# A change to a kernel

A Trainium2 kernel in raw Bass. Each change is traced through the code before it is run; then its result is given, and at the end why.

## The inputs

From the reference program:

~~~python
D_MODEL = 1024
BATCH = 1
SEQ = 128
DEPTH = 2
DEC_BATCH = 1
DEC_SEQ = 512
PAST_LEN = 128
GRID_W = 64
HEAD_DIM = 64
ATT_HEADS = 8
ATT_KV = 2
ATT_GROUP = ATT_HEADS // ATT_KV
WIN_HEADS = 8
WIN_KV = 2
WIN_GROUP = WIN_HEADS // WIN_KV
WINDOW = 128
Q_BLOCK = 128
ML_HEADS = 4
ML_DK = 64
ML_DV = 128
ML_CHUNK = 128
BRANCH_W = 512
N_BRANCH = 3
ROPE_THETA = 10000.0
AXIS_DIM = HEAD_DIM // 2
LN_EPS = 1e-6
RMS_EPS = 1e-6
F32 = jnp.float32
SPLIT_SIZES = (
    ATT_HEADS * HEAD_DIM, ATT_KV * HEAD_DIM, ATT_KV * HEAD_DIM, BRANCH_W,
    ML_HEADS * ML_DK, ML_HEADS * ML_DK, ML_HEADS * ML_DV, ML_HEADS * ML_DV,
    4 * ML_HEADS, BRANCH_W,
    WIN_HEADS * HEAD_DIM, WIN_KV * HEAD_DIM, WIN_KV * HEAD_DIM, BRANCH_W,
    N_BRANCH * D_MODEL,
)
N_IN = sum(SPLIT_SIZES)
kernel_name = 'hybrid_diffusion_prefix_trunk'
_drawn_inputs = setup_inputs
def setup_inputs(seed: int = 0) -> dict:
    key = jax.random.key(seed)
    ks = jax.random.split(key, 21)
    D = D_MODEL
    beta = (8.0 * DEPTH) ** -0.25
    def nrm(k, shape, scale=1.0):
        return jax.random.normal(k, shape, F32) * scale
    gate_bias_base = jnp.array([0.0, 3.0, 0.0, 3.0], F32)[None, :, None]
    return {
        'x_prompt': nrm(ks[0], (BATCH, SEQ, D)),
        'x_sample': nrm(ks[1], (DEC_BATCH, DEC_SEQ, D)),
        'cache_attn_k': nrm(ks[2], (DEC_BATCH, DEPTH, ATT_KV, PAST_LEN, HEAD_DIM)),
        'cache_attn_v': nrm(ks[3], (DEC_BATCH, DEPTH, ATT_KV, PAST_LEN, HEAD_DIM)),
        'cache_win_k': nrm(ks[4], (DEC_BATCH, DEPTH, WIN_KV, PAST_LEN, HEAD_DIM)),
        'cache_win_v': nrm(ks[5], (DEC_BATCH, DEPTH, WIN_KV, PAST_LEN, HEAD_DIM)),
        'state_mlstm_C': nrm(ks[6], (DEC_BATCH, DEPTH, 2, ML_HEADS, ML_DV, ML_DK), 0.1),
        'state_mlstm_n': nrm(ks[7], (DEC_BATCH, DEPTH, 2, ML_HEADS, ML_DK), 0.3),
        'state_mlstm_m': nrm(ks[8], (DEC_BATCH, DEPTH, 2, ML_HEADS)),
        'c': nrm(ks[9], (DEC_BATCH, D)),
        'c_ctx': nrm(ks[10], (D,)),
        'w_mod': nrm(ks[11], (DEPTH, D, 3 * D), 0.5 * D ** -0.5),
        'b_mod': nrm(ks[12], (DEPTH, 3 * D), 0.02),
        'w_in': nrm(ks[13], (DEPTH, D, N_IN), D ** -0.5),
        'qk_gain': 1.0 + nrm(ks[14], (DEPTH, 2, HEAD_DIM), 0.02),
        'sink_logit': nrm(ks[15], (DEPTH, WIN_KV, WIN_GROUP), 0.5),
        'mlstm_gate_bias': gate_bias_base + nrm(ks[16], (DEPTH, 4, ML_HEADS), 0.1),
        'w_branch': nrm(ks[17], (DEPTH, N_BRANCH, BRANCH_W, D), BRANCH_W ** -0.5),
        'w_out': nrm(ks[18], (DEPTH, D, D), beta * D ** -0.5),
        'ln_gain': 1.0 + nrm(ks[19], (DEPTH, D), 0.02),
        'ln_bias': nrm(ks[20], (DEPTH, D), 0.02),
    }
def setup_inputs(seed=0):
    import zlib
    import numpy as np
    out = dict(_drawn_inputs(seed))
    spreads = {}
    factors = {'cache_attn_k': 8.0,
     'cache_attn_v': 8.0,
     'cache_win_k': 8.0,
     'cache_win_v': 8.0,
     'state_mlstm_C': 8.0,
     'state_mlstm_n': 7.556,
     'state_mlstm_m': 7.739,
     'qk_gain': 2.736,
     'sink_logit': 64.0}
    for name, (base, spread) in spreads.items():
        noise = np.random.default_rng([zlib.crc32(name.encode()), seed]).standard_normal(out[name].shape)
        drawn = base * np.exp(spread * noise) if base else spread * noise
        out[name] = jnp.asarray(drawn.astype(out[name].dtype))
    for name, factor in factors.items():
        out[name] = (out[name] * factor).astype(out[name].dtype)
    return out
~~~

## The kernel

This version passes the check below. Parts that the changes do not touch are left out, as marked.

~~~python
from contextlib import ExitStack
import concourse.bass as bass
from concourse import mybir
F32 = mybir.dt.float32
F32R = mybir.dt.float32r
BF16 = mybir.dt.bfloat16
ALU = mybir.AluOpType
ACT = mybir.ActivationFunctionType
AX = mybir.AxisListType
P = 128
DEPTH = 2
D = 1024
KD = D // P
LT = 4
T = LT + 1
TOK = T * P
# ... lines 17 to 31 left out
BRANCH = {"A": 0, "B": 1, "C": 2}
MERGE_ORDER = ("A", "C", "B")
CHUNKS = [(0, 0), (1, 3), (0, 1), (1, 2), (0, 2), (1, 1), (0, 3), (1, 0), (0, LT), (1, LT)]
ROW0 = (0, 32)
GR = 36
# ... lines 37 to 51 left out
PV_AFTER = {"A": PT_AFTER + 4, "C": PT_AFTER + 5}
# ... lines 53 to 63 left out
class Pieces:
    def __init__(self):
# ... lines 66 to 68 left out
        self.last = {}
# ... lines 70 to 75 left out
        self.before = {}
        self.holder = {}
        self.turn = 0
    def add(self, layer, key, matrix, blocks, *columns, slots=None, of=None, by_act=False, last=T - 1):
        self.first[layer, key] = len(self.items)
        self.chunk[key] = blocks // 2
        for i, k in enumerate(range(0, blocks, 2)):
            p = len(self.items)
            same = [q for q in range(p) if (self.items[q][0] == "mod") == (matrix == "mod")]
            self.inner.append(sum(q not in self.last for q in same) if matrix != "mod" else len(same))
# ... lines 86 to 99 left out
        if matrix != "mod":
            self.last[len(self.items) - 1] = (layer, (*key, last))
class PsumPlan:
    def __init__(self):
        self.count = [0] * 8
        self.last = [None] * 8
# ... lines 106 to 108 left out
    def take(self, key, *banks):
        key = (self.layer, key)
        before = sorted({self.last[b] for b in banks if self.last[b]})
        lead = banks[0]
        self.count[lead] += 1
        for b in banks:
            self.last[b] = (lead, self.count[lead])
        self.use[key] = (lead, self.count[lead], before)
    def roll(self, key):
        self.take(key, self.rolling % 8)
        self.rolling += 1
    def roll_pair(self, key):
        self.rolling += self.rolling % 8 == 7
        self.take(key, self.rolling % 8, self.rolling % 8 + 1)
# ... lines 123 to 127 left out
KV_SLOTS = ("T1", "T2", "A1", "A2")
Q_SLOTS = ("M1", "M2", "w0", "w1")
Z_SLOTS = ("T1", "T2", "w0", "w1")
Z_STEPS = [(c, i) for two in ((0, 1), (2, 3)) for part in ((0, 1), (2, 3)) for c in two for i in part]
Z_BANKS = (0, 2, 0, 6)
def z_turns(l, br):
    if (l, br) == (1, "A"):
        return {3: ("qT", 0, 4), 5: ("qT", 1, 6), 8: ("kT", 0, 4), 9: ("kT", 1, 5), 10: ("kT", 2, 2),
                11: ("kT", 3, 3), 12: ("kT", 4, 2), 13: ("kT", 5, 3), 14: ("qT", 2, 4), 15: ("qT", 3, 4)}
    return {2: ("kT", 0, 4), 3: ("kT", 1, 5), 4: ("kT", 2, 6), 5: ("kT", 3, 7), 6: ("kT", 4, 4),
            7: ("kT", 5, 5), 8: ("qT", 0, 4), 10: ("qT", 1, 2), 13: ("qT", 2, 2), 15: ("qT", 3, 4)}
OUT_FIRST = (0, 1, 2)
def out_calls(l):
    if l == 0:
        return [(hf, OUT_FIRST) for hf in range(2)] + [(hf, (3, 4)) for hf in range(2)]
    return [(hf, OUT_FIRST) for hf in range(2)] + [(hf, (t,)) for t in (3, 4) for hf in range(2)]
def plan_program():
    pieces, psum = Pieces(), PsumPlan()
    for l in range(DEPTH):
        psum.layer = l
        plan_layer(l, pieces, psum)
    return pieces, psum
def late_modulation(l, psum, s):
    n = s - MOD_FROM
    if n >= 0 and n % 4 == 0 and n // 4 < len(LATE_CHUNKS[l]):
        psum.take(("gmod", n // 4), 6 + n // 4 % 2)
    n = s - MOD_FROM - 5
    if n >= 0 and n % 4 == 0 and n // 4 < len(LATE_CHUNKS[l]) and LATE_CHUNKS[l][n // 4][1] < 4:
        psum.take(("gmodT", n // 4), 6 + n // 4 % 2)
def plan_layer(l, pieces, psum):
    def add(*a, **k):
        pieces.add(l, *a, **k)
    kv_columns = [(base + NH * HD, 2 * KV * HD) for base in (COL_A, COL_C)]
    if l == 0:
        add(("kv",), "in", KD, *kv_columns)
        add(("A", "q"), "in", KD, (COL_A, HALF))
        for half in range(2):
            if half == 0:
                psum.take(("mod", 0), 5)
                for k in range(4):
                    psum.take(("xT", k), k)
                psum.take(("xTc", 0), 4)
                psum.take(("mod", 1), 6)
            else:
                psum.take(("mod", 2), 5)
                psum.take(("mod", 3), 6)
            for n in (2 * half, 2 * half + 1):
                psum.take(("modT", n), 5 + n % 2)
            if half == 1:
                for k in range(4, 8):
                    if k == 4:
                        psum.take(("xTc", 1), 7)
                    psum.take(("xT", k), 5 + k % 2)
            if half == 0:
                for t in range(T):
                    psum.take(("kv", t), t)
        for t in range(T):
            psum.roll(("A", "q", t))
    else:
        add(("kv",), "in", KD, *kv_columns, slots=KV_SLOTS, by_act=True)
        add(("A", "q"), "in", KD, (COL_A, HALF), slots=Q_SLOTS, by_act=True)
        for t in range(T):
            if t == 0:
                psum.take(("xT", 0), 4, 5)
            psum.take(("kv", t), 6 - 4 * (t % 2))
            if t + 1 < T:
                psum.take(("xT", t + 1), *((0, 1) if t % 2 == 0 else (4, 5)))
            psum.take(("A", "q", t), 7 - 4 * (t % 2))
        psum.rolling = 1
    for br in MERGE_ORDER:
        if br != "B":
            base = COL_A if br == "A" else COL_C
            for name, col in (("q", 0), ("z", NH * HD + 2 * KV * HD)):
                if (br, name) == ("A", "q"):
                    continue
                z = name == "z"
                add((br, name), "in", KD, (base + col, HALF), slots=Z_SLOTS if z else None,
                    by_act=z and br == "A", last=3 if z else T - 1)
                if not z:
                    for t in range(T):
# ... lines 208 to 218 stand in the diff
                    add(("gmod", ll, c), "mod", KD, (c * HALF, HALF), of=ll)
            for s in range(STEPS[br]):
                if s < NL:
                    psum.take((br, "S", s), *((2 * (s % 2), 2 * (s % 2) + 1) if br == "A" else (s % 3,)))
                if s == 1:
                    psum.take((br, "qT", LT), *((6, 7) if br == "A" else (4, 5)))
                if s == NL:
                    psum.take((br, "Sctx"), *((0, 1) if br == "A" else (6, 7)))
                p = s - PT_AFTER
                if 0 <= p < NL:
                    psum.take((br, "PT", p), (4 if br == "A" else 3) + p % 2)
                    if br == "A" and p % 4 == 0:
                        psum.take((br, "P5", p // 4), 6)
                if br == "C":
                    late_modulation(l, psum, s)
                v = s - PV_AFTER[br]
                if 0 <= v < NL and v % (2 * LT) == 0:
                    psum.take((br, "O", v // (2 * LT)), 7 if br == "A" else 5)
        else:
            for name, col in (("qk", 0), ("gates", None), ("v", 512), ("T", None), ("o", 1024)):
                if name == "gates":
                    psum.roll(("B", "gates", 0))
                    psum.roll(("B", "gates", 1))
                elif name == "T":
                    for t in range(T):
                        psum.roll(("B", "qkT", t))
                    psum.roll(("B", "C0T"))
                else:
# ... lines 247 to 254 stand in the diff
                if n < T:
                    psum.take(("B", "z", n), n)
                for item in slot:
                    psum.take(("B", *item), 5 + items % 3)
                    items += 1
# ... lines 260 to 268 stand in the diff
            add((br, "G", hf), "in", KD, (COL_G + i * D + hf * HALF, HALF))
            add((br, "BR", hf), ("branch", i), BW // P, (hf * HALF, HALF))
            for name in ("G", "BR"):
                for t in range(T):
                    psum.roll((br, name, hf, t))
                if br != "B" and (name, hf) == ("G", 0):
                    keys = [(br, "PTctx", 0), (br, "PTctx", 1), (br, "Octx")]
                    for key in keys:
                        psum.roll(key)
                    if br == "C":
                        for i in range(4):
                            psum.take(("gate", i), psum.use[l, keys[i % 3]][0])
                if (br, name, hf) == ("B", "G", 0):
                    for c in range(T):
                        psum.take(("B", "yT", c), 1 + c % 3)
    for t in range(T):
        if t < 3:
            psum.roll_pair(("mT", t))
    for hf in range(2):
        add(("out", hf), "out", KD, (hf * HALF, HALF), slots=OUT_SLOTS[hf])
    for n, (hf, tiles) in enumerate(out_calls(l)):
        for t in tiles:
            if (l, hf, t) == (DEPTH - 1, 1, LT):
                psum.roll(("out", 1, LT, 0))
                psum.roll(("out", 1, LT, 1))
            else:
                psum.roll(("out", hf, t))
        if n == 0:
            for t in (3, 4):
                psum.roll_pair(("mT", t))
def trunk_kernel(nc, x_prompt, x_sample, cache_attn_k, cache_attn_v, cache_win_k, cache_win_v,
                 state_C, state_n, state_m, c, c_ctx, w_mod, b_mod, w_in, qk_gain, sink_logit,
                 gate_bias, w_branch, w_out, ln_gain, ln_bias, consts,
                 y_prompt, y_sample, new_attn_k, new_attn_v, new_win_k, new_win_v,
                 new_C, new_n, new_m):
    pieces, psum = plan_program()
    NP = len(pieces.items)
    ctx = ExitStack()
    with ctx:
        ctx.enter_context(nc.allow_non_contiguous_dma(reason="states and columns of a few elements"))
        place = [0]
        base = nc.sbuf_base + (-nc.sbuf_base) % 64
        def at(name, shape, dt, offset):
            return nc.alloc_sbuf_tensor_at(name, shape, dt, offset=base + offset)
        def fixed(name, shape, dt, size=4):
            n = size
            for s in shape[1:]:
                n *= s
            n += -n % 32
            where = place[0]
            place[0] += n
            return at(name, shape, dt, where)
        def sem(name):
            return ctx.enter_context(nc.semaphore(name))
        act_T = fixed("act_T", [P, 2, KD, TOK], F32R)
        y_at = place[0]
        place[0] += 2 * 4 * TOK * 4
        wsp = fixed("wsp", [P, 2, 2, 2, HALF], F32R)
        merged_at = place[0]
        merged = fixed("merged", [P, T, D], F32)
        raw = fixed("raw", [P, 3, 2, HALF], F32)
        gate_at = place[0]
        gate_bc = fixed("gate_bc", [P, 2, D], F32)
        kv2 = at("kv2", [P, T, 2, KV * HD], F32, gate_at)
        ident = fixed("ident", [P, P], F32)
        rope = fixed("rope", [P, 2, LT, HD], F32)
        masks = fixed("masks", [P, 5, P], BF16, 2)
        ones = fixed("ones", [P, P], F32)
        cached = fixed("cached", [P, 2, 2, KV * HD], F32)
        C0 = fixed("C0", [P, 2, MH, HD], F32)
        n0 = fixed("n0", [P, 2, 2], F32)
        gains = fixed("gains", [P, 2, HD], F32)
        sink = fixed("sink", [P, 2, NH], F32)
        modc = fixed("modc", [P, 2 * KD, 2], F32)
        csil = fixed("csil", [P, KD, 32], F32)
        mrow = fixed("mrow", [P, 2, P], F32)
        bmod = fixed("bmod", [P, P], F32)
        gwraw = fixed("gwraw", [P, KD, 4 * MH], F32)
        gbias = fixed("gbias", [P, 1], F32)
        mcol = fixed("mcol", [P, 8], F32)
# ... lines 349 to 376 left out
        wcb = fixed("wcb", [P, 4, T], F32)
# ... lines 378 to 422 left out
        cols = at("cols", [P, T, 3, GR], F32, arena + 47200)
# ... lines 424 to 487 left out
        m_hi = each("m_hi")
# ... lines 489 to 501 left out
        def wait_done(eng, key, layer=None):
            lead, n, _ = use(key, layer)
            eng.wait_ge(bank_done[lead], n)
# ... lines 505 to 508 left out
        def done(key):
            return bank_done[bank_of(key)], 1
        def bank(key, second=0):
            return pb[:, bank_of(key) + second, :]
        def pair(key, inner):
            b = bank_of(key)
            return pb[:, b:b + 2, :].rearrange("p b (n i) -> p (b n) i", i=inner)
# ... lines 516 to 518 left out
        def wait_piece(eng, p):
            eng.wait_ge(raw_in[p % 3], pieces.loaded[p])
            former = pieces.before[p]
            if former in pieces.last:
                layer, key = pieces.last[former]
# ... lines 524 to 532 left out
            elif matrix == "out" and name == "M":
                wait_full(eng, ("mT", T - 1), l)
# ... lines 535 to 538 left out
            elif name == "T" and p >= pieces.first[l, ("C", "z")]:
# ... lines 540 to 548 left out
        def tile_cols(t):
            return slice(t * P, (t + 1) * P)
        @block.sync
        def _(sp):
# ... lines 553 to 561 left out
            for l in range(DEPTH):
# ... lines 563 to 636 left out
                for p in range(pieces.first[l, ("kv",)] + (3 if l == 0 else 0),
# ... lines 638 to 640 left out
                    if p == pieces.first[l, ("C", "G", 0)]:
# ... lines 642 to 677 left out
        def _(pool):
# ... lines 679 to 687 left out
            def split(p):
# ... lines 689 to 698 left out
                for j in range(2):
                    ins = pool.tensor_tensor(lo[:, j, :], raw[:, p % 3, j, 0:width], hi[:, j, :].bitcast(F32), ALU.subtract)
                ins.then_inc(raw_used, 1)
            def split_late(p, l):
                g = pieces.first[l, ("C", "G", 0)]
# ... lines 704 to 774 left out
        def _(pe):
# ... lines 776 to 779 left out
            for l in range(DEPTH):
# ... lines 781 to 839 left out
                def act_lhs(a, k, t):
                    return act_T[:, a, k, tile_cols(t)]
# ... lines 842 to 924 left out
                def attention(br):
                    bi = 0 if br == "A" else 1
                    kv_of = kvt if br == "A" else kv2
                    if br == "C":
# ... lines 929 to 938 left out
                    def gate_path():
                        first, turns = pieces.first[l, (br, "z")], z_turns(l, br)
                        for n, (c, i) in enumerate(Z_STEPS):
# ... lines 942 to 948 left out
                            for j in range(2):
                                k = 2 * i + j
                                for m, (a, wa) in enumerate(((0, 0), (0, 1), (1, 0))):
                                    for h in range(2):
                                        mm = pe.matmul(pb[:, b + h, 0:320], w[:, wa, j, tile_cols(c)],
                                                       act_T[:, a, k, h * 320:(h + 1) * 320],
# ... lines 955 to 1072 left out
                    for s in range(STEPS[br]):
# ... lines 1074 to 1081 left out
                        if br == "C":
# ... lines 1083 to 1085 left out
                    def context(i, t):
# ... lines 1087 to 1090 left out
                        if br == "C" and (i, t) == (2, T - 1):
# ... lines 1092 to 1095 left out
                def mlstm():
# ... lines 1097 to 1099 left out
                    for i, cs in enumerate((slice(0, TOK // 2), slice(TOK // 2, TOK))):
                        acquire(("B", "gates", i))
                        for k in range(KD):
                            for n, (a, part) in enumerate(((0, 0), (0, 1), (1, 0))):
                                mm = pe.matmul(pb[:, bank_of(("B", "gates", i)), 0:cs.stop - cs.start],
                                               gw[:, part, k, :], act_T[:, a, k, cs],
# ... lines 1106 to 1110 left out
                        transpose_blocks(("B", "qkT", t), lambda i: tokqk[:, t, i // 2, tile_cols(i % 2)], 4)
# ... lines 1112 to 1114 left out
                    def columns():
                        pe.wait_ge(rows_act[l], 4)
                        acquire(("B", "cols"))
                        acquire(("B", "wcb"))
                        for t in range(T):
                            b = bank_of(("B", "cols") if t < LT else ("B", "wcb"))
# ... lines 1121 to 1123 left out
                            if t == LT - 1:
                                mm.then_inc(*full(("B", "cols")))
                        for d in range(2):
                            last = r1[0:GR, (P - 1 if d == 0 else 0)::P]
                            for h in range(MH):
                                r = ROW0[d] + h
                                n = 128 + (2 * d + h // 2) * T
                                mm = pe.matmul(pb[half(h % 2), bank_of(("B", "wcb")), n:n + T],
                                               ident[0:GR, r:r + 1].to_broadcast([GR, HD]), last,
                                               start=True, stop=True)
                        mm.then_inc(*full(("B", "wcb")))
# ... lines 1135 to 1191 left out
                    def scores(c):
                        t = ORDER[c]
                        key = ("B", "ST", c)
# ... lines 1195 to 1203 left out
                    def outputs(c, d):
                        t = ORDER[c]
                        key = ("B", "ND", c, d)
# ... lines 1207 to 1222 left out
                        else:
                            wait_done(pe, ("B", "ST", c))
# ... lines 1225 to 1240 left out
                            transpose_blocks(("B", "yT", c), lambda n: hs[:, ORDER[c], tile_cols(n)], 4)
                def merged_turned(t):
                    pe.wait_ge(merged_ready[l], t + 1)
                    transpose_blocks(("mT", t), lambda i: merged[:, t, tile_cols(i)], KD)
# ... lines 1245 to 1247 left out
                for bi, br in enumerate(MERGE_ORDER):
# ... lines 1249 to 1274 left out
                for n, (hf, tiles) in enumerate(calls):
                    project(("out", hf), tiles=tiles, tile_ready=(lambda t: wait_done(pe, ("mT", t))) if hf == 0 else None,
# ... lines 1277 to 1297 left out
        def _(act):
# ... lines 1299 to 1313 left out
            for l in range(DEPTH):
# ... lines 1315 to 1337 left out
                def q_rounded(br, t):
                    bi = 0 if br == "A" else 1
                    if br == "C" and t == LT:
# ... lines 1341 to 1344 left out
                if l == 0:
                    for k in range(0, KD, 2):
# ... lines 1347 to 1356 left out
                        act.copy(act_T[:, 0, k, :], ufull[:, 0, :]).then_inc(u_hi[0], 1)
# ... lines 1358 to 1362 left out
                        act.copy(act_T[:, 0, k + 1, :], ufull[:, 1, :]).then_inc(u_hi[0], 1)
                    for t in range(T):
                        of_kv(t)
                def attention(br):
# ... lines 1367 to 1380 left out
                    def turned(what, t):
# ... lines 1382 to 1386 left out
                        else:
                            act.copy(qT[:, :, tile_cols(t)], pair((br, "qT", t), P)).then_inc(*done((br, "qT", t)))
# ... lines 1389 to 1441 left out
                    def exponent_context(part):
                        b = bank_of((br, "Sctx"))
                        if part == 0:
                            act.wait_ge(nm_ready[l], (bi + 1) * (NL + 1))
                            if br == "C":
# ... lines 1447 to 1452 left out
                    def exponent(s):
# ... lines 1454 to 1461 left out
                        if br == "C":
# ... lines 1463 to 1500 left out
                    for s in range(STEPS[br]):
                        if s == 1:
                            turned("qT", LT)
                        if br == "C" and s < NL:
# ... lines 1505 to 1520 left out
                    if br == "C":
# ... lines 1522 to 1526 left out
                def mlstm():
# ... lines 1528 to 1544 left out
                        act.copy(kTm[:, :, tile_cols(t)], src[:, 1]).then_inc(*done(("B", "qkT", t)))
# ... lines 1546 to 1556 left out
                    def decay(m):
                        key = ("B", "GB", m)
                        wait_full(act, key)
                        if m == 0:
                            wait_done(act, ("B", "wcb"))
                        d = m if m < 2 else (m - 2) // MH
                        for i in range(LT):
# ... lines 1564 to 1566 left out
                            ins = act.activation(dst, pb[:, bank_of(key), tile_cols(i)], ACT.Exp,
                                                 bias=cols[:, t, 0, r:r + 1], scale=-1.0)
# ... lines 1569 to 1579 left out
                    for c in range(T):
                        t = ORDER[c]
                        for d in range(2):
                            key = ("B", "ND", c, d)
# ... lines 1584 to 1593 left out
                        act.copy(yT[:, 0, :, tile_cols(ORDER[c])], bank(("B", "yT", c)).rearrange("p (j q) -> p j q", j=4))\
                            .then_inc(y_hi[l], 1)
                for bi, br in enumerate(MERGE_ORDER):
# ... lines 1597 to 1609 left out
                for t in range(T):
                    wait_full(act, ("mT", t))
                    act.mul(act_T[:, 0, :, tile_cols(t)], pair(("mT", t), P), 0.5).then_inc(m_hi[l], 1)
                if l == 0:
# ... lines 1614 to 1623 left out
                    def modulated(t):
# ... lines 1625 to 1628 left out
                        src = pair(("xT", t), P)
# ... lines 1630 to 1634 left out
                        act.copy(act_T[:, 0, :, tile_cols(t)], utmp[t % 2][:, :, :]).then_inc(*done(("xT", t)))
# ... lines 1636 to 1672 left out
        def _(dve):
# ... lines 1674 to 1682 left out
            for l in range(DEPTH):
# ... lines 1684 to 1705 left out
                if l == 0:
# ... lines 1707 to 1716 left out
                    for t in range(T):
                        dve.tensor_scalar(xh[:, t, :], xh[:, t, :], mv2[:, t, 0:1], rstd2[:, t:t + 1],
                                          ALU.subtract, ALU.mult).then_inc(xn_ready[0], 1)
# ... lines 1720 to 1730 left out
                    def u_lo(k):
                        dve.wait_ge(u_hi[0], k + 1)
                        dve.tensor_tensor(act_T[:, 1, k, :], ufull[:, k % 2, :], act_T[:, 0, k, :].bitcast(F32), ALU.subtract)\
# ... lines 1734 to 1783 left out
                def k_lo(br):
                    bi, kv_of = branch(br)
                    dve.wait_ge(k_done[here[0]], bi + 1)
                    for t in range(T + 1):
                        dve.wait_ge(k_hi[here[0]], bi * (T + 1) + t + 1)
                        src = (kv_of[:, t, 0, :] if t < T else cached[:, bi, 0, :]).rearrange("p (v d) -> p v d", v=KV)
                        for e in range(2):
                            ins = dve.tensor_tensor(ks[:, t, :, 1, e, :], src, ks[:, t, :, 0, e, :],
                                                    ALU.subtract)
# ... lines 1793 to 1830 left out
                def q_lo(br, t):
                    bi, _ = branch(br)
                    dve.wait_ge(q_hi[here[0]], bi * T + t + 1)
                    dve.tensor_tensor(tokq[:, t, :, 1, :], tokq[:, t, :, 1, :], tokq[:, t, :, 0, :],
                                      ALU.subtract).then_inc(q_ready[here[0]], 1)
# ... lines 1836 to 1847 left out
                def attention(br):
                    bi, kv_of = branch(br)
                    if br == "C":
# ... lines 1851 to 1902 left out
                    def normalise_context():
                        wait_done(dve, (br, "Sctx"))
                        total = lsumc[:, :]
                        if br == "C":
# ... lines 1907 to 1933 left out
                    def normalise(s):
# ... lines 1935 to 1937 left out
                        if br == "C":
# ... lines 1939 to 1943 left out
                        total = den if br == "C" else lsum
# ... lines 1945 to 1955 left out
                    def y_lo_context():
                        dve.wait_ge(y_hi[l], bi * T + T)
                        dve.tensor_tensor(yT[:, 1, :, HALF:TOK], ytmp[:, :].rearrange("p (j q) -> p j q", j=4),
                                          yT[:, 0, :, HALF:TOK].bitcast(F32), ALU.subtract).then_inc(y_ready[l], 1)
# ... lines 1960 to 1966 left out
                    def y_lo(j):
                        dve.wait_ge(y_hi[l], bi * T + j + 1)
                        cs = slice(0, HALF)
                        dve.tensor_tensor(yT[:, 1, j, cs], ytmp[:, :], yT[:, 0, j, cs].bitcast(F32), ALU.subtract)\
# ... lines 1971 to 1983 left out
                    for s in range(STEPS[br]):
# ... lines 1985 to 1989 left out
                        if br == "C":
# ... lines 1991 to 2001 left out
                def mlstm():
                    wait_full(dve, ("C", "BR", 1, T - 1))
# ... lines 2004 to 2009 left out
                    for d in range(2):
                        for g in range(2):
                            o = 64 * g + ROW0[d]
                            ins = dve.tensor_tensor(gw[:, 1, :, o:o + MH],
                                                    gwraw[:, :, (2 * d + g) * MH:(2 * d + g + 1) * MH],
                                                    gw[:, 0, :, o:o + MH].bitcast(F32), ALU.subtract)
# ... lines 2016 to 2033 left out
                    step(dve.scalar_tensor_tensor(out=rf[0:GR, :], in0=rf[0:GR, :], scalar=0.0, in1=r1[0:GR, :],
                                                  op0=ALU.min, op1=ALU.subtract))
# ... lines 2036 to 2043 left out
                    step(dve.tensor_tensor(rw[0:GR, :], rw[0:GR, :], rb[0:GR, :], ALU.subtract))
                    for n, (d, t) in enumerate(CHUNKS):
                        r = slice(ROW0[d], ROW0[d] + MH)
                        last = t * P + (P - 1 if d == 0 else 0)
# ... lines 2048 to 2050 left out
                        if t == LT or 0 <= to < LT:
                            step(dve.tensor_tensor(mcol[r, to:to + 1], rb[r, last:last + 1], rg[r, last:last + 1],
                                                   ALU.add))
                    tiles = lambda row: row[0:GR, :].rearrange("p (t q) -> p t q", t=T)
                    dve.tensor_tensor(tiles(r1), tiles(rg), mcol[0:GR, 0:T].unsqueeze(2).to_broadcast([GR, T, P]),
                                      ALU.subtract)
                    dve.tensor_tensor(rb[0:GR, :], rb[0:GR, :], rg[0:GR, :], ALU.add)
                    for d in range(2):
                        r = slice(ROW0[d], ROW0[d] + MH)
                        g3 = rg[r, :].rearrange("p (t q) -> p t q", t=T)[:, :, (P - 1 if d == 0 else 0)]
                        ins = dve.tensor_tensor(rf[r, :].rearrange("p (t q) -> p t q", t=T),
                                                rw[r, :].rearrange("p (t q) -> p t q", t=T),
                                                g3.unsqueeze(2).to_broadcast([MH, T, P]), ALU.subtract)
                    ins.then_inc(rows_dve[l], 1)
                    for i, (split, row, n) in enumerate(((RX, rg, TOK), (R1X, r1, HALF))):
                        dve.wait_ge(rx_hi[l], i + 1)
                        dve.tensor_tensor(split[GR_LO:GR2, :], row[0:GR, 0:n], split[0:GR, :].bitcast(F32),
                                          ALU.subtract).then_inc(rx_ready[l], 1)
# ... lines 2069 to 2071 left out
                    dve.tensor_copy(CT[:, :, 0, :, 0:DV], bank(("B", "C0T")).rearrange("p (a j v) -> p a j v", a=2, j=2))\
                        .then_inc(*done(("B", "C0T")))
                    wait_full(dve, ("B", "cols"))
                    dve.tensor_copy(cols[:, 0:LT, :, :].rearrange("p t a r -> p (t a r)"),
                                    bank(("B", "cols"))[:, 0:LT * 3 * GR]).then_inc(*done(("B", "cols")))
                    wait_full(dve, ("B", "wcb"))
                    b = bank_of(("B", "wcb"))
                    dve.tensor_copy(cols[:, LT, :, :].rearrange("p a r -> p (a r)"), pb[:, b, 0:3 * GR])
                    dve.tensor_copy(wcb[:, :, :].rearrange("p a t -> p (a t)"), pb[:, b, 128:128 + 4 * T])\
                        .then_inc(*done(("B", "wcb")))
                    wait_done(dve, ("B", "cols"))
                    wait_done(dve, ("B", "wcb"))
                    for n in range(8):
                        d, i = n % 2, n // 2
                        t = LT if n >= 2 * (LT - 1) else (i if d == 0 else LT - 1 - i)
                        dve.tensor_tensor(kw[:, n, :].rearrange("p (h d) -> p h d", h=MH),
                                          tokqk[:, t, 1, :].rearrange("p (h d) -> p h d", h=MH),
                                          cols[:, t, 2, ROW0[d]:ROW0[d] + MH].unsqueeze(2).to_broadcast([P, MH, HD]),
                                          ALU.mult).then_inc(kw_ready[l], 1)
                    dve.wait_ge(kw_ready[l], 8)
                    dve.tensor_copy(pick[:, :, :].rearrange("p m (b q) -> p (m b) q", b=2),
                                    own[:, :].bitcast(F32).unsqueeze(2).to_broadcast([P, 2 * MH, HD])).then_inc(pick_ready[l], 1)
                    def query_decay(m):
                        key = ("B", "W", m)
                        d, j = m // 2, m % 2
                        if m == 0:
                            for t in range(LT):
                                wait_done(dve, ("B", "qkT", t))
                        wait_full(dve, key)
                        dve.tensor_tensor(qw[:, d, j, :], bank(key), qTm[:, j, 0:HALF], ALU.mult).then_inc(*done(key))
                    def state_update(n):
                        key = ("B", "CS", n)
                        d, i = n % 2, n // 2
                        t = i if d == 0 else LT - 1 - i
                        wait_full(dve, key)
                        if i:
                            wait_done(dve, ("B", "CS", n - 2))
                        else:
                            wait_done(dve, ("B", "C0T"))
                        for j in range(2):
                            ins = dve.scalar_tensor_tensor(out=CT[:, d, i + 1, j, :], in0=CT[:, d, i, j, :],
                                                           scalar=wcb[:, 2 * d + j, t:t + 1],
                                                           in1=pb[:, bank_of(key), j * 256:j * 256 + DV + 1],
                                                           op0=ALU.mult, op1=ALU.add)
                        ins.then_inc(*done(key))
                    def final_state(d):
                        key = ("B", "CX", d)
                        wait_full(dve, key)
                        dve.tensor_copy(co[:, d, 0:256], bank(key)[:, 0:256])
                        dve.tensor_copy(co[0:1, d, 256:512], pb[0:1, bank_of(key), 256:512]).then_inc(*done(key))
                    def gate_z(t):
                        dve.wait_ge(z_tanh[l], 8 + t + 1)
                        z = ztmp[:, t % 2, :]
                        dve.scalar_tensor_tensor(out=z, in0=z, scalar=1.0, in1=bank(("B", "z", t)),
                                                 op0=ALU.add, op1=ALU.mult).then_inc(*done(("B", "z", t)))
                    def gate_zo(t):
                        wait_done(dve, ("B", "o", t))
                        wait_done(dve, ("B", "z", t))
                        dve.scalar_tensor_tensor(out=zo[:, t, :], in0=zo[:, t, :], scalar=1.0, in1=ztmp[:, t % 2, :],
                                                 op0=ALU.add, op1=ALU.mult).then_inc(zo_ready[l], 1)
                    for n, slot in enumerate(SLOTS):
                        t = n - 3 * T
                        for what, m in slot:
                            if what != "GB":
                                {"W": query_decay, "CS": state_update, "CX": final_state}[what](m)
                        if t >= 0:
                            gate_z(t)
                            if t < T - 1:
                                gate_zo(t)
                    def decayed(c, d):
                        t = ORDER[c]
                        n = 2 * c + d
                        wait_full(dve, ("B", "ST", c))
                        wait_done(dve, ("B", "GB", d if t == LT else 1 + 2 * MH))
                        if n >= 3:
                            wait_full(dve, ("B", "ND", (n - 3) // 2, (n - 3) % 2))
                        e = (emc[:, d, :, :] if t == LT else em[:, d, :, t, :]).rearrange("p (j b) q -> p b j q", b=2)
                        b = bank_of(("B", "ST", c))
                        ins = dve.tensor_tensor(sT[:, (n + 1) % 3, :, :, :], pb[:, b:b + 2, 0:2 * P]
                                                .rearrange("p b (j q) -> p b j q", j=2), e, ALU.mult)
                        ins.then_inc(*(done(("B", "ST", c)) if d else (st_ready[l], 1)))
                    def denominator(c, d):
                        t = ORDER[c]
                        key = ("B", "ND", c, d)
                        b = bank_of(key)
                        wait_full(dve, key)
                        total = pb[:, b:b + 2, DV::256]
                        step(dve.scalar_tensor_tensor(out=dn[:, d, :, :], in0=total, scalar=-1.0,
# ... lines 2160 to 2165 stand in the diff
                        for d in range(2):
                            wait_done(dve, ("B", "ND", c, d))
                        dve.tensor_tensor(hs[:, t, :], hs[:, t, :], t4[:, c % 2, :], ALU.add).then_inc(t4_used[l], 1)
                        dve.wait_ge(t4_used[l], c + 1)
                        dve.wait_ge(zo_ready[l], T if t == LT else t + 1)
                        dve.scalar_tensor_tensor(out=hs[:, t, :], in0=hs[:, t, :], scalar=0.25, in1=zo[:, t, :],
                                                 op0=ALU.mult, op1=ALU.mult).then_inc(hy_ready[l], 1)
                    for d in range(2):
                        decayed(0, d)
                    for c in range(T):
                        for d in range(2):
                            if c + 1 < T:
                                decayed(c + 1, d)
                            denominator(c, d)
                        if c:
                            finish(c - 1)
                        else:
                            gate_zo(T - 1)
                    finish(T - 1)
                    dve.wait_ge(stored[l], 16 * (4 + 6))
                    for c in range(T):
                        cs = tile_cols(ORDER[c])
# ... lines 2188 to 2193 stand in the diff
                    else:
                        attention(br)
                    for hf in range(2):
# ... lines 2197 to 2207 stand in the diff
                                if br == MERGE_ORDER[-1] and hf == 1:
# ... lines 2209 to 2219 stand in the diff
                gated_at = {}
                ends = {}
                def gated(hf, t):
                    key = ("out", hf, t)
                    gated_at[hf, t] = len(gated_at) % 2
                    wait_full(dve, key)
                    dve.tensor_tensor(ot[:, gated_at[hf, t], :], bank(key), gate_bc[:, 1 if t == LT else 0, hf * HALF:(hf + 1) * HALF],
                                      ALU.mult).then_inc(*done(key))
                def added(hf, t):
                    cs = slice(hf * HALF, (hf + 1) * HALF)
                    wait_done(dve, ("out", hf, t))
                    step(dve.scalar_tensor_tensor(out=xh[:, t, cs], in0=xh[:, t, cs], scalar=ALPHA,
                                                  in1=ot[:, gated_at[hf, t], :], op0=ALU.mult, op1=ALU.add))
                    ends[hf, t] = marked(dve.bn_stats(out=stats[:, t, hf, :], in_=xh[:, t, cs]))
                def mean(t):
                    dve.wait_ge(dve_step[l], ends[1, t])
                    step(dve.bn_aggr(out=mv[:, t, :], in_=stats[:, t, :, :].rearrange("p a b -> p (a b)")))
                    dve.tensor_scalar(ve[:, t:t + 1], mv[:, t, 1:2], EPS, None, ALU.add).then_inc(ln_var[l], 1)
                    dve.scalar_tensor_tensor(out=xh[:, t, :], in0=xh[:, t, :], scalar=mv[:, t, 0:1],
                                             in1=lnrow[:, 0, :], op0=ALU.subtract, op1=ALU.mult)\
                        .then_inc(centred[l], 1)
                def scaled(t):
                    dve.wait_ge(ln_rstd[l], t + 1)
                    dve.wait_ge(centred[l], t + 1)
                    dve.scalar_tensor_tensor(out=xh[:, t, :], in0=xh[:, t, :], scalar=rstd[:, t:t + 1],
                                             in1=lnrow[:, 1, :], op0=ALU.mult, op1=ALU.add).then_inc(x1_ready[l], 1)
                def next_mean(t):
                    dve.wait_ge(x1_ready[l], t + 1)
                    for i in range(2):
                        ins = dve.bn_stats(out=stats2[:, t, i, :], in_=xh[:, t, i * HALF:(i + 1) * HALF])
                    step(ins)
                    step(dve.bn_aggr(out=mv2[:, t, :], in_=stats2[:, t, :, :].rearrange("p a b -> p (a b)")))
                    dve.tensor_scalar(ve2[:, t:t + 1], mv2[:, t, 1:2], EPS, None, ALU.add).then_inc(xn_var[1], 1)
                def next_shift(t):
                    dve.wait_ge(xn_rstd[1], t + 1)
                    dve.scalar_tensor_tensor(out=nmr[:, t:t + 1], in0=mv2[:, t, 0:1], scalar=-1.0,
                                             in1=rstd2[:, t:t + 1], op0=ALU.mult, op1=ALU.mult).then_inc(next_ready[1], 1)
                def modulated(t):
                    w = 1 if t == LT else 0
                    wait_full(dve, ("xT", t), 1)
                    if t >= 2:
                        dve.wait_ge(u_ready[1], t - 1)
                    src = pb[:, use(("xT", t), 1)[0]:use(("xT", t), 1)[0] + 2, :].rearrange("p b (n i) -> p (b n) i", i=P)
                    for k in range(KD // 2):
                        ins = dve.tensor_scalar(utmp[t % 2][:, k, :], src[:, k, :], modc[:, KD + k, w:w + 1],
                                                modc[:, k, w:w + 1], ALU.mult, ALU.add)
                    ins.then_inc(u_half[1], 1)
                def remainder(t):
                    wait_done(dve, ("xT", t), 1)
                    dve.tensor_tensor(act_T[:, 1, :, tile_cols(t)], utmp[t % 2][:, :, :],
                                      act_T[:, 0, :, tile_cols(t)].bitcast(F32), ALU.subtract).then_inc(u_ready[1], 1)
                gated(0, 0)
                gated(0, 1)
                added(0, 0)
                gated(0, 2)
                added(0, 1)
                added(0, 2)
                gated(1, 0)
                added(1, 0)
                mean(0)
                gated(1, 1)
                gated(1, 2)
                scaled(0)
                if l == 0:
                    next_mean(0)
                added(1, 1)
                if l == 0:
                    next_shift(0)
                mean(1)
                added(1, 2)
                scaled(1)
                if l == 0:
                    next_mean(1)
                    modulated(0)
                    mean(2)
                    remainder(0)
                    next_shift(1)
                    scaled(2)
                    next_mean(2)
                    gated(0, 3)
# ... lines 2300 to 2337 left out
                else:
# ... lines 2339 to 2366 left out
                    dve.scalar_tensor_tensor(out=xh[:, LT, :], in0=xh[:, LT, :], scalar=mv[:, LT, 0:1],
                                             in1=lnrow[:, 0, :], op0=ALU.subtract, op1=ALU.mult)\
# ... lines 2369 to 2417 left out
~~~

## The check

Each version is built for the chip and then run in the instruction-level simulator with its race detector on. The run must end, and the outputs must be finite and agree with the reference within bounds. A version can fail by a data race, a semaphore race, a deadlock, NaN or inf, wrong values, a read of memory that it has not written, or a refusal by the build. The simulator fills memory that was never written with NaN and refuses most reads of bytes that still belong to an earlier tile.

## Change 1, to the kernel above

~~~diff
--- before.py
+++ after.py
@@ -208,11 +208,14 @@
                         psum.roll((br, name, t))
                     continue
                 turns = z_turns(l, br)
+                other = 2 if (l, br) == (0, "C") else 0
                 for n, (c, i) in enumerate(Z_STEPS):
                     if i == 0:
-                        psum.take((br, "z", c), Z_BANKS[c], Z_BANKS[c] + 1)
+                        b = Z_BANKS[c] ^ other if Z_BANKS[c] < 4 else Z_BANKS[c]
+                        psum.take((br, "z", c), b, b + 1)
                     if n in turns:
                         what, t, b = turns[n]
+                        b = b ^ other if b < 4 else b
                         psum.take((br, what, t), *((b,) if what == "kT" else (b, b + 1)))
             if br == "C":
                 for ll, c in LATE_CHUNKS[l]:
@@ -247,8 +250,8 @@
                     add(("B", name), "in", KD, (COL_B + col, HALF))
                     for t in range(T):
                         psum.roll(("B", name, t))
-            psum.take(("B", "cols"), 5)
-            psum.take(("B", "wcb"), 6)
+            psum.take(("B", "cols"), 7)
+            psum.take(("B", "wcb"), 4 if l == 0 else 5)
             add(("B", "z"), "in", KD, (COL_B + COL_B_GATES + 4 * MH - COL_B, HALF))
             items = 0
             for n, slot in enumerate(SLOTS):
@@ -260,9 +263,10 @@
             psum.take(("B", "ST", 0), 6, 7)
             for c in range(T):
                 if c + 1 < T:
-                    psum.take(("B", "ST", c + 1), *((4, 5) if c % 2 == 0 else (6, 7)))
+                    psum.take(("B", "ST", c + 1), *((0, 1) if c == 0 else (4, 5) if c % 2 == 0 else (6, 7)))
                 for d in range(2):
-                    psum.take(("B", "ND", c, d), 2 * d, 2 * d + 1)
+                    b = 4 if (c, d) == (0, 0) else 2 * d
+                    psum.take(("B", "ND", c, d), b, b + 1)
             psum.rolling = 4
         for hf in range(2):
             i = BRANCH[br]
@@ -2160,6 +2164,8 @@
                                                       in1=cols[:, t, 1, ROW0[d]:ROW0[d] + MH]
                                                       .rearrange("p (j b) -> p b j", b=2), op0=ALU.mult, op1=ALU.max))
                         step(dve.tensor_tensor(dn[:, d, :, :], dn[:, d, :, :], total, ALU.max))
+                        if c:
+                            wait_done(dve, ("B", "ND", c - 1, d))
                         dve.reciprocal(rdn[:, d, :, :], dn[:, d, :, :]).then_inc(rdn_ready[l], 1)
                     def finish(c):
                         t = ORDER[c]
@@ -2188,6 +2194,11 @@
                         dve.wait_ge(y_hi[l], 2 * T + c + 1)
                         dve.tensor_tensor(yT[:, 1, :, cs], bank(("B", "yT", c)).rearrange("p (j q) -> p j q", j=4),
                                           yT[:, 0, :, cs].bitcast(F32), ALU.subtract).then_inc(*done(("B", "yT", c)))
+                def merged_lo(t):
+                    dve.wait_ge(m_hi[l], t + 1)
+                    dve.scalar_tensor_tensor(out=act_T[:, 1, :, tile_cols(t)], in0=pair(("mT", t), P), scalar=0.5,
+                                             in1=act_T[:, 0, :, tile_cols(t)].bitcast(F32), op0=ALU.mult,
+                                             op1=ALU.subtract).then_inc(*done(("mT", t)))
                 for bi, br in enumerate(MERGE_ORDER):
                     if br == "B":
                         mlstm()
@@ -2197,11 +2208,17 @@
                         cs = slice(hf * HALF, (hf + 1) * HALF)
                         for t in range(T):
                             key = (br, "BR", hf, t)
+                            last = (br, hf, t) == (MERGE_ORDER[-1], 1, T - 1)
+                            if last:
+                                merged_lo(0)
                             wait_full(dve, key)
                             wait_done(dve, (br, "G", hf, t))
                             dst = merged[:, t, cs] if bi == 0 else mt[:, t % 2, :]
                             dve.scalar_tensor_tensor(out=dst, in0=tg[:, t, :], scalar=1.0, in1=bank(key),
                                                      op0=ALU.add, op1=ALU.mult).then_inc(*done(key))
+                            if last:
+                                merged_lo(1)
+                                merged_lo(2)
                             if bi:
                                 wait_done(dve, key)
                                 ins = dve.tensor_tensor(merged[:, t, cs], merged[:, t, cs], mt[:, t % 2, :], ALU.add)
@@ -2209,11 +2226,8 @@
                                     ins.then_inc(merged_ready[l], 1)
                                 else:
                                     step(ins)
-                for t in range(T):
-                    dve.wait_ge(m_hi[l], t + 1)
-                    dve.scalar_tensor_tensor(out=act_T[:, 1, :, tile_cols(t)], in0=pair(("mT", t), P), scalar=0.5,
-                                             in1=act_T[:, 0, :, tile_cols(t)].bitcast(F32), op0=ALU.mult,
-                                             op1=ALU.subtract).then_inc(*done(("mT", t)))
+                for t in (3, 4):
+                    merged_lo(t)
                 dve.wait_ge(late_in[l], 16 * (T + 2))
                 for i in range(4):
                     wait_done(dve, ("gate", i))
~~~

### Trace

1. Inventory, in diff order.
- Hunk 1: for (layer 0, "C"), banks 0/1 and 2/3 swap for `z` and `qT`. z0, z1, z2 go from 0, 2, 0 to 2, 0, 2; qT1 and qT2 go from 2 to 0.
- Hunk 2: `cols` moves from bank 5 to 7; `wcb` moves from 6 to 4 (layer 0) or 5 (layer 1).
- Hunk 3: ("B","ST",1) moves from 4,5 to 0,1; ("B","ND",0,0) moves from 0,1 to 4,5.
- Hunk 4: `denominator` gains `wait_done(dve, ("B","ND",c-1,d))` before `reciprocal(rdn...)`.
- Hunks 5 to 7: `merged_lo` is the old body under a name. Tile 0 now runs before the last BR is read, tiles 1 and 2 after it, tiles 3 and 4 after the loops.

2. How the ledger works. `take` records, for every bank of a key, the last (lead, count). `wait_done` waits for `bank_done[lead] >= n`. A pair waits for the last user of both banks, so a moved bank keeps its exclusion if PE issues in plan order. The risks left are cycles, and orders that the old banks gave for free.

3. Hunk 1. `Z_STEPS` starts z0 at n=0, z1 at 2, z2 at 8 and z3 at 10. Turns put qT0 at n=8 (4,5), qT1 at 10, qT2 at 13 and qT3 at 15 (4,5). New pair 0,1: z1, qT1, qT2. New pair 2,3: z0, z2. z1's last step is n=7, before qT1 at n=10. z0's last step is n=5, before z2 at n=8. This is the old pattern mirrored, and kT uses no bank below 4.

4. What precedes hunk 1's banks? Layer 0 rolls: A q 0..4, G0 5..9, three context keys 10..12, BR0 13..17, G1 18..22, BR1 23..27, C q 28..32. C q sits in 4,5,6,7,0. z0 at 2,3 now follows BR1 tiles 3 and 4 (rolls 26, 27), and z1 follows C q tile 4 in bank 0. Old z0 already waited for that tile, so this needs no event sooner than before.

5. After hunk 1, S0 (bank 0) waits for qT2 and S2 for z2; formerly S0 waited for z2 and S2 for qT2. z2 was already freed without S0. Could ACT copy qT2 only after waiting on S0? `turned("qT", LT)` at s=1 shares 4,5 with qT3, which follows qT2 in the plan. The other `turned` calls are left out; no printed line puts qT2 behind S0.

6. Hunk 2, layer 0. B rolls: qk 56..60, gates 61,62, v 63..67, T 68..72, C0T 73, o 74..78. Bank 7 was last qkT3 and bank 4 was last o2. The old banks 5 and 6 waited for o3 and o4, later events of that list. The new waits are weaker.

7. Hunk 2, layer 1. With `rolling = 1`, B starts at 52: qk 52..56, gates 57,58, v 59..63, T 64..68, C0T 69 (bank 5), o 70..74 (6,7,0,1,2). `cols` waits for o1 and `wcb` for C0T. The C0T release is the DVE copy into `CT`, which stands before `wait_full(dve, ("B","cols"))`, so no cycle there. o1 is new here, but layer 0 formerly needed o3 and o4 before these banks under the printed per-layer code.

8. Followers of hunk 2. Slot items rotate over 5,6,7. In layer 0 items 0 and 1 no longer wait for `cols` and `wcb`; item 2 waits for `cols`, and z4 in bank 4 waits for `wcb`. Can ACT read `cols` too early in `decay(0)`? `wait_done(act, ("B","wcb"))` stands there, and the `wcb` increment is on a DVE copy after both `cols` copies on a strict FIFO. Both copies out of the `wcb` bank precede its release. In layer 1 item 0 waits for `wcb` itself. DVE needs no slot item to finish either copy.

9. Hunk 3, order of takes: ST0 (6,7), ST1 (0,1), ND00 (4,5), ND01 (2,3), ST2 (6,7), ND10 (0,1), ND11 (2,3), ST3 (4,5), ND20 (0,1), and so on. ST1 waits for z0 and z1. ND00 waits for z4 and bank 5's last item. `gate_z(4)` belongs to the slot loop, which DVE ends before `decayed(0, 0)`, so ND00 can start.

10. Cycle through ND10? It waits for ST1's release, made by `decayed(1, 1)`. DVE runs decayed(1,0), denominator(0,0), decayed(1,1), denominator(0,1). `decayed(1,1)` (n=3) waits for ND00 full, which PE issued earlier. ST3 waits for ND00's release, by ACT after the first reciprocal. ST2 waits for ST0, released by `decayed(0,1)`. ND40 waits for ND30 and ST4 for ST2, as formerly. The chain moves.

11. sT slots: n=3 writes slot 1 again after ND00 full, and n=4 writes slot 2 after ND01 full. These waits name keys, so the bank move leaves them whole.

12. What did the old bank give for free? ND10 full implied ND00 released, so ACT had finished with `rdn[:, 0]`. Now ND10 can be full while ACT still scales ND00 by it. The added wait for (c=1, d=0) is `bank_done[4]` at ND00's count, directly before `reciprocal`, which closes the overwrite. `dn[:, 0]` is rewritten before that wait, but its last reader is the earlier DVE reciprocal; denominator(0,1) has two `step`s behind it on the FIFO, whose completion covers it.

13. Could the added wait hang? ND(c-1,d) needs `rdn_ready` from the previous trip, already issued, and for `t4` at most `finish(c-3)`. The next lead-4 increment is ST3's, by `decayed(3,1)` in trip c=2, so the wait cannot be met by a stranger.

14. Hunks 6 and 7, cycle test. `psum.rolling = 4`: G0 4..8, BR0 9..13, G1 14..18, BR1 19..23. BR1 tiles 0..4 sit in 3,4,5,6,7. mT0 takes 0,1 (after G1 tiles 2,3), mT1 takes 2,3 (G1 tile 4, BR1 tile 0), mT2 takes 4,5 (BR1 tiles 1,2). None needs bank 7, so `merged_lo(0)` before the last combine does not hold its own bank. `merged_ready` is 4 by then, and mT0..mT2 need at most 3.

15. `merged_lo(1)` and `(2)` stand before tile 4's add. mT3 and mT4 follow the first out call in the plan, so mT0..mT2 do not need `merged_ready` 5. ACT's loop goes t=0 upwards, each behind `wait_full`. PE's exact placement is left out; placing mT0 after BR tile 4 would only delay DVE.

16. Data of the move: act_T columns are written after mT full, behind G1's reads on PE, whose matmuls complete in order. BR reads `yT`. `mt` still has `wait_done(dve, key)` before the add. mT releases go to leads 0, 2 and 4, after their former ones. Operands are as before: one PSUM input, SBUF output.

17. Weighing: no fault found in printed lines. The riskiest new access is the `rdn[:, 0]` rewrite at c=1, closed by `wait_done(dve, ("B", "ND", c - 1, d))`. What remains is left-out ACT and PE order, where a deadlock would be the likeliest surprise. The forecast is a pass.

Verdict before the run: it passes the check (chance of passing: 82 in 100).

### Result

The version passed the check. It also gave the right result on a Trainium2 chip.

## Why change 1 passed

A near version failed with a data race:

~~~text
RaceCondition: Single-core race (core 0)
WRITE(rdn_98) without proper synchronization with prior op READ(rdn_98) which is Activation instruction #403, but this WRITE is only synchronized with Activation instructions through #402.
Prior Instruction I-11963 : ACT Activation wait:S[rdn_ready0]>=1 out=[dt.float32@hs_157_set+2048:[[2560, 128], [1, 128]]] in=[dt.float32@pb_set+2048:[[4096, 128], [1, 128]], 0, dt.float32@rdn_98_set:[[8, 128], [1, 1]], 0] func=ActivationFunctionType.Identity 
Current Instruction I-14280 : DVE Reciprocal wait:S[dve_step0]>=217 out=[dt.float32@rdn_98_set:[[8, 128], [1, 4]]] in=[dt.float32@dn_96_set:[[8, 128], [1, 4]]]  update:S[rdn_ready0]++1
~~~

From that version to this one:

~~~diff
--- before.py
+++ after.py
@@ -2165,4 +2165,6 @@
                                                       .rearrange("p (j b) -> p b j", b=2), op0=ALU.mult, op1=ALU.max))
                         step(dve.tensor_tensor(dn[:, d, :, :], dn[:, d, :, :], total, ALU.max))
+                        if c:
+                            wait_done(dve, ("B", "ND", c - 1, d))
                         dve.reciprocal(rdn[:, d, :, :], dn[:, d, :, :]).then_inc(rdn_ready[l], 1)
                     def finish(c):
~~~

The riskiest place is `rdn[:, 0]` at c=1. Before the change, ("B","ND",0,0) and ("B","ND",1,0) both took banks 0,1. PE could fill the second only after ACT had released the first, so `wait_full(dve, key)` in `denominator(1, 0)` also showed that ACT had finished reading `rdn[:, 0]`. Now `b = 4 if (c, d) == (0, 0) else 2 * d` puts ND(0,0) in banks 4,5, while ND(1,0) waits in 0,1 only for ST1, which DVE releases. That order is gone, and `wait_done(dve, ("B", "ND", c - 1, d))` before the reciprocal restores it.

The near version lacks only that wait. Its message pairs ACT's read of `rdn_98_set` at offset 0 with DVE's `Reciprocal` writing four elements there. The ACT instruction reads `pb_set+2048`; with 4096 elements per partition in eight banks, this is bank 4, so ND(0,0). DVE is synchronized only through Activation #402, and the read is #403.

The deciding rule, that an overwrite must wait for an earlier reader on another engine, comes from the message; the skill pages agree that engines order only through semaphores. The new wait closes no cycle, because ND(c-1,d) needs a reciprocal that DVE has already issued, and the passing run bears this out. At c=1, d=0 no other key can meet it early, because the next lead-4 increment after ND(0,0)'s is ST3's, in trip c=2.

The trace in hindsight. The forecast was right. Step 12 decided it: it names the order that the shared bank gave free and the line that replaces it, and the near version's race is that very pair. Recounted and correct: the layer 0 rolls 56 to 78, C0T at 69 in bank 5 for layer 1, the sT slots 1 and 2 for n=3 and n=4, and BR1 tiles in banks 3 to 7. Steps 5, 10, 13 and 15 rested partly on left-out PE or ACT lines, and step 14 on the unprinted advance of `roll_pair`; the passing run shows no deadlock or race there.

To carry over. When a PSUM plan moves one of two successive tiles to another bank, list every SBUF buffer whose reuse was ordered only through the old bank's release, here `rdn`, and find an explicit wait for each.
